# A change to a kernel

A Trainium2 kernel in Tile for eight cores. Each change is traced through the code before it is run; then its result is given, and at the end why.

## The inputs

From the reference program:

~~~python
D_MODEL = 1024
BATCH = 1
SEQ = 1024
DEPTH = 1
N_SB_HEADS = 8
SB_HEAD_DIM = 64
SB_WIDTH = N_SB_HEADS * SB_HEAD_DIM
POOL_WINDOWS = (2, 4, 8, 16)
N_POOL_GROUPS = len(POOL_WINDOWS)
POOL_GROUP_DIM = 128
POOL_WIDTH = N_POOL_GROUPS * POOL_GROUP_DIM
MIX_WIDTH = SB_WIDTH + POOL_WIDTH
IN_PROJ_WIDTH = 3 * SB_WIDTH + POOL_WIDTH
Q_BLOCK = 128
N_EXPERT_GROUPS = 4
EXPERTS_PER_GROUP = 4
N_EXPERTS = N_EXPERT_GROUPS * EXPERTS_PER_GROUP
TOP_K_IN_GROUP = 2
EXPERT_HIDDEN = 512
DEEPNORM_ALPHA = (2.0 * DEPTH) ** 0.25
DEEPNORM_BETA = (8.0 * DEPTH) ** -0.25
LN_EPS = 1e-5
N_MOD = 6
kernel_name = "hybrid_stickbreak_pool_hmoe_deepnorm_adaln"
_drawn_inputs = setup_float32
def setup_float32(seed: int = 0) -> dict:
    key = jax.random.key(0)
    ks = jax.random.split(key, 20)
    f32 = jnp.float32
    n = lambda k, shape, s: jax.random.normal(k, shape, f32) * s
    d = D_MODEL
    w_in = n(ks[4], (DEPTH, d, IN_PROJ_WIDTH), d ** -0.5)
    v_cols = jnp.zeros((IN_PROJ_WIDTH,), f32).at[2 * SB_WIDTH:3 * SB_WIDTH].set(1.0)
    w_in = w_in * (1.0 + (DEEPNORM_BETA - 1.0) * v_cols)
    return {
        "x": n(ks[0], (BATCH, SEQ, d), 1.0),
        "c": n(ks[1], (BATCH, d), 1.0),
        "w_ada": n(ks[2], (DEPTH, d, N_MOD * d), 0.1 * d ** -0.5),
        "b_ada": n(ks[3], (DEPTH, N_MOD * d), 0.01),
        "w_in": w_in,
        "w_pool": n(ks[5], (DEPTH, N_POOL_GROUPS, POOL_GROUP_DIM, POOL_GROUP_DIM), POOL_GROUP_DIM ** -0.5),
        "pool_scale": 1.0 + n(ks[6], (DEPTH, POOL_WIDTH), 0.05),
        "w_out": n(ks[7], (DEPTH, MIX_WIDTH, d), DEEPNORM_BETA * MIX_WIDTH ** -0.5),
        "ln1_g": 1.0 + n(ks[8], (DEPTH, d), 0.02),
        "ln1_b": n(ks[9], (DEPTH, d), 0.02),
        "w_router_group": n(ks[10], (DEPTH, d, N_EXPERT_GROUPS), d ** -0.5),
        "b_router_group": n(ks[11], (DEPTH, N_EXPERT_GROUPS), 0.01),
        "w_router_expert": n(ks[12], (DEPTH, d, N_EXPERTS), d ** -0.5),
        "b_router_expert": n(ks[13], (DEPTH, N_EXPERTS), 0.01),
        "w_gate": n(ks[14], (DEPTH, N_EXPERTS, d, EXPERT_HIDDEN), d ** -0.5),
        "w_up": n(ks[15], (DEPTH, N_EXPERTS, d, EXPERT_HIDDEN), DEEPNORM_BETA * d ** -0.5),
        "w_down": n(ks[16], (DEPTH, N_EXPERTS, EXPERT_HIDDEN, d), DEEPNORM_BETA * EXPERT_HIDDEN ** -0.5),
        "ln2_g": 1.0 + n(ks[17], (DEPTH, d), 0.02),
        "ln2_b": n(ks[18], (DEPTH, d), 0.02),
    }
def setup_float32(seed=0):
    import zlib
    import numpy as np
    out = dict(_drawn_inputs(seed))
    spreads = {}
    factors = {'b_ada': 6.167,
     'pool_scale': 3.402,
     'ln1_g': 24.574,
     'ln1_b': 23.372,
     'b_router_group': 200.0,
     'b_router_expert': 200.0,
     'ln2_g': 23.757,
     'ln2_b': 23.998,
     'w_router_expert': 19.226,
     'w_router_group': 6.523,
     'w_gate': 5.814,
     'w_up': 5.431,
     'w_down': 5.434}
    for name, (base, spread) in spreads.items():
        noise = np.random.default_rng([zlib.crc32(name.encode()), seed]).standard_normal(out[name].shape)
        drawn = base * np.exp(spread * noise) if base else spread * noise
        out[name] = __import__('jax').numpy.asarray(drawn.astype(out[name].dtype))
    for name, factor in factors.items():
        out[name] = (out[name] * factor).astype(out[name].dtype)
    return out
def setup_inputs():
    return {k: jnp.asarray(v).astype(jnp.bfloat16) for k, v in setup_float32(0).items()}
~~~

## The kernel

This version passes the check below. Lines that stand in the diff are not repeated here, as marked.

~~~python
import numpy as np
import concourse.bass as bass
from concourse import mybir
F32 = mybir.dt.float32
F16 = mybir.dt.float16
BF = mybir.dt.bfloat16
U32 = mybir.dt.uint32
ACT = mybir.ActivationFunctionType
OP = mybir.AluOpType
AX = mybir.AxisListType
ALPHA = 2.0 ** 0.25
EPS = 1e-5
GROUPS = [list(range(8))]
CAP = 40
def input_shard_spec():
# ... lines 16 to 23 stand in the diff
    for g, w in enumerate((2, 4, 8, 16)):
        for t in range(128):
            for s in range(128):
                if 0 <= t - s < w:
                    b[g, s, 0, t] = 1.0 / w
                    b[g, s, 2, t] = 1.0 / min(t + 1, w)
                if 0 <= t + 128 - s < w:
                    b[g, s, 1, t] = 1.0 / w
            b[g, t, 0, t] -= 1.0
            b[g, t, 2, t] -= 1.0
    return b.astype(np.float16)
def kernel(tc, ins, outs):
    from contextlib import ExitStack
    nc = tc.nc
    V, S, T, G, SY = nc.vector, nc.scalar, nc.tensor, nc.gpsimd, nc.sync
    pid = nc.partition_id()
    idx = np.arange(128)
    poolc = nc.inline_tensor(_pool_consts(), name="poolc")
    tri_np = np.zeros((128, 5, 128), np.float16)
    tri_np[:, 0, :] = -1.0 * (idx[:, None] >= idx[None, :])
    tri_np[:, 1, :] = -1.0
    tri_np[:, 2, :] = np.eye(128)
    tri_np[:, 3, :] = (idx[:, None] <= idx[None, :])
    tri_np[:, 4, :] = -30000.0 * (idx[:, None] >= idx[None, :])
    tric = nc.inline_tensor(tri_np, name="tric")
    eyec = nc.inline_tensor(np.eye(128, dtype=np.float32), name="eyec")
    iotac = nc.inline_tensor(np.tile(np.arange(1, CAP + 1, dtype=np.float16)[None, :], (128, 16)), name="iotac")
    misc_np = np.zeros((128, 16), np.float32)
    misc_np[:, 0:16] = np.arange(16)[None, :]
    miscc = nc.inline_tensor(misc_np, name="miscc")
    with ExitStack() as ctx:
        ep = ctx.enter_context
        cst = ep(tc.tile_pool(name="cst", bufs=1))
        wk = ep(tc.tile_pool(name="wk", bufs=2))
        big = ep(tc.tile_pool(name="big", bufs=1))
        psA = ep(tc.tile_pool(name="psA", bufs=6, space=bass.MemoryType.PSUM))
        psO = ep(tc.tile_pool(name="psO", bufs=2, space=bass.MemoryType.PSUM))
        def pst(name, shape=(128, 512), dt=F32):
# ... lines 62 to 89 stand in the diff
        G.memset(warm[:], 1.0)
        G.tensor_tensor(warm[:, 0:1], warm[:, 0:1], half[:, 0:1], OP.pow)
        def stats(srcs, nm, eps):
            s6 = cst.tile([128, len(srcs), 6], F32, name=nm + "s")
            mvx = cst.tile([128, 2], F32, name=nm + "m")
            rr = cst.tile([128, 1], F32, name=nm + "r")
            for h, a in enumerate(srcs):
                V.bn_stats(s6[:, h, :], a)
            V.bn_aggr(mvx[:], s6[:])
            V.tensor_scalar(rr[:], mvx[:, 1:2], eps, None, OP.add)
            G.tensor_tensor(rr[:], rr[:], half[:, 0:1], OP.pow)
            return mvx[:, 0:1], rr[:, 0:1]
        mu0, rr0 = stats([xo[:, 0:512], xo[:, 512:1024]], "l0", EPS)
        xn = big.tile([128, 1024], F16, name="xn", tag="xn")
        xT = big.tile([128, 8, 128], F16, name="xT", tag="xT")
        xg = [big.tile([128, 8, 4, 128], F16, name="xg%d" % h, tag="xg%d" % h) for h in range(2)]
        for h in range(2):
            V.tensor_scalar(xn[:, h * 512:(h + 1) * 512], xo[:, h * 512:(h + 1) * 512], mu0, rr0, OP.subtract, OP.mult)
            pt = pst("pt", (128, 4, 128), F16)
            for i in range(4):
# ... lines 110 to 155 stand in the diff
            if k % 3 < 2:
                V.tensor_scalar(ws[:, k], win[:, k].rearrange("p s c -> p (s c)"), sc1[:, k:k + 1], None, OP.mult)
# ... lines 158 to 176 stand in the diff
        for kh in range(2):
            for h in range(2):
                for i in range(4):
                    k = kh * 4 + i
                    T.matmul(pq[h][:], ws[:, k, 0:128], xg[kh][:, 4 * h:4 * h + 4, i, :], start=(k == 0), stop=(k == 7))
        for h in range(2):
# ... lines 183 to 195 stand in the diff
        for h in range(2):
            for kb in range(4 * h + 4):
                offs[kb, h] = n0 - max(kb * 128, h * 512)
                n0 += (h + 1) * 512 - max(kb * 128, h * 512)
        offs2, n0 = {}, 0
        for h in range(2):
            for kb in range(4 * h + 3):
                a = max((kb + 1) * 128, h * 512)
                offs2[kb, h] = n0 - a
                n0 += (h + 1) * 512 - a
        def sp(kb, h, a, e):
            o = offs[kb, h]
            return spt[:, o + a:o + e]
        def ss(kb, h, a, e):
            o = offs2[kb, h]
            return sst[:, o + a:o + e]
        def rng(kb, h):
            lo = kb * 128
            return lo, max(lo, h * 512), (h + 1) * 512
        def logits(pz, kb, h, last):
            lo, a, e = rng(kb, h)
            o = h * 512
            dg = lo >= h * 512
# ... lines 219 to 226 stand in the diff
                S.activation(sp(kb, h, a, e), pz[:, a - h * 512:], ACT.Softplus)
                if kb > 0:
                    if lo >= h * 512:
                        V.tensor_copy(ss(kb - 1, h, a, a + 128), sp(kb, h, a, a + 128))
                        if a + 128 < e:
                            V.tensor_tensor(ss(kb - 1, h, a + 128, e), ss(kb, h, a + 128, e), sp(kb, h, a + 128, e), OP.add)
                    else:
                        V.tensor_tensor(ss(kb - 1, h, a, e), ss(kb, h, a, e), sp(kb, h, a, e), OP.add)
        po = [psO.tile([128, 512], F32, name="po%d" % h, tag="o") for h in range(2)]
        def att(h):
            o = h * 512
            for kb in range(4 * h + 4):
                lo, a, e = rng(kb, h)
                pz = pst("pz2")
                logits(pz, kb, h, False)
                a2 = a + 128 if lo >= o else a
                T.matmul(pz[:, a - o:], tri[:, 0, :], sp(kb, h, a, e), start=False, stop=(a2 >= e))
                if a2 < e:
                    T.matmul(pz[:, a2 - o:], tri[:, 1, :], ss(kb, h, a2, e), start=False, stop=True)
# ... lines 246 to 279 stand in the diff
        iot = cst.tile([128, 16, CAP], F16, name="iot")
        msc = cst.tile([128, 16], F32, name="msc")
        eye32 = cst.tile([128, 128], F32, name="eye32")
        wg = big.tile([128, 2, 8, 512], BF, name="wg")
# ... lines 284 to 292 stand in the diff
        SY.dma_start(out=wr[:, :, 0:4], in_=ins["w_router_group"][0].rearrange("(k p) n -> p k n", p=128))
        SY.dma_start(out=wr[:, :, 4:20], in_=ins["w_router_expert"][0].rearrange("(k p) n -> p k n", p=128))
        SY.dma_start(out=br[:, 0:4], in_=ins["b_router_group"][0:1, :].to_broadcast([128, 4]))
        SY.dma_start(out=br[:, 4:20], in_=ins["b_router_expert"][0:1, :].to_broadcast([128, 16]))
        SY.dma_start(out=iot[:].rearrange("p a b -> p (a b)"), in_=iotac[:, :])
        SY.dma_start(out=msc[:], in_=miscc[:, :])
        SY.dma_start(out=eye32[:], in_=eyec[:, :])
        for x in range(2):
# ... lines 301 to 337 stand in the diff
            sl = slice(h * 512, (h + 1) * 512)
            V.scalar_tensor_tensor(x1[:, sl], pmix[h][:], mu, lnr[:, 0, sl], OP.subtract, OP.mult)
            V.scalar_tensor_tensor(x1[:, sl], x1[:, sl], rr, lnr[:, 1, sl], OP.mult, OP.add)
        mu2, rr2 = stats([x1[:, 0:512], x1[:, 512:1024]], "l2", EPS)
        xn32 = big.tile([128, 1024], F32, name="xn32")
        xn16 = big.tile([128, 1024], F16, name="xn16", tag="xn")
        xnT = big.tile([128, 8, 128], F32, name="xnT", tag="ws")
        nmr = cst.tile([128, 1], F32, name="nmr")
        V.scalar_tensor_tensor(nmr[:], mu2, -1.0, rr2, OP.mult, OP.mult)
        for h in range(2):
            sl = slice(h * 512, (h + 1) * 512)
            V.tensor_scalar(xn32[:, sl], x1[:, sl], mu2, rr2, OP.subtract, OP.mult)
            S.activation(xn16[:, sl], x1[:, sl], ACT.Identity, bias=nmr[:], scale=rr2)
            pt = pst("ptr", (128, 4, 128))
            for i in range(4):
                k = h * 4 + i
                T.transpose(pt[:, i, :], xn32[:, k * 128:(k + 1) * 128], eye32[:])
            V.tensor_copy(xnT[:, h * 4:(h + 1) * 4], pt[:])
        pl = pst("pl", (128, 20))
        for k in range(8):
            T.matmul(pl[:], xnT[:, k, :], wrm[:, k, :], start=(k == 0), stop=(k == 7))
        lg = cst.tile([128, 20], F32, name="lg")
        V.tensor_tensor(lg[:], pl[:], brr[:], OP.add)
        gm = cst.tile([128, 4], F32, name="gm")
        gs = cst.tile([128, 8], F32, name="gs")
        g8 = cst.tile([128, 8], F32, name="g8")
        V.memset(g8[:], -3.0e38)
        V.tensor_copy(g8[:, 0:4], lg[:, 0:4])
        gv = cst.tile([128, 8], F32, name="gv")
        gi = cst.tile([128, 8], U32, name="gi")
        V.max(gv[:], g8[:])
        V.max_index(gi[:], gv[:], g8[:])
        V.tensor_scalar(gs[:, 1:2], gv[:, 0:1], -1.0, None, OP.mult)
        S.activation(gm[:], lg[:, 0:4], ACT.Exp, bias=gs[:, 1:2], accum_out=gs[:, 2:3])
        gif = cst.tile([128, 8], F32, name="gif")
        V.tensor_copy(gif[:], gi[:])
        pen = cst.tile([128, 4], F32, name="pen")
        V.tensor_scalar(pen[:], msc[:, 0:4], gif[:, 0:1], -3.0e38, OP.not_equal, OP.mult)
        em = cst.tile([128, 16], F32, name="em")
        V.tensor_tensor(em[:].rearrange("p (g j) -> p g j", g=4), lg[:, 4:20].rearrange("p (g j) -> p g j", g=4), pen[:].unsqueeze(2).to_broadcast([128, 4, 4]), OP.add)
        ev = cst.tile([128, 8], F32, name="ev")
        ei = cst.tile([128, 8], U32, name="ei")
        V.max(ev[:], em[:])
        V.max_index(ei[:], ev[:], em[:])
        eif = cst.tile([128, 8], F32, name="eif")
        V.tensor_copy(eif[:], ei[:])
        c1 = cst.tile([128, 16], F32, name="c1")
        c2 = cst.tile([128, 16], F32, name="c2")
        sel = cst.tile([128, 16], F16, name="sel")
        V.tensor_scalar(c1[:], msc[:, 0:16], eif[:, 0:1], None, OP.is_equal)
        V.tensor_scalar(c2[:], msc[:, 0:16], eif[:, 1:2], None, OP.is_equal)
        V.tensor_tensor(sel[:], c1[:], c2[:], OP.add)
        prk = pst("prk", (128, 16))
        T.matmul(prk[:], tri[:, 3, :], sel[:], start=True, stop=True)
        rk = cst.tile([128, 16], F16, name="rk")
        V.tensor_tensor(rk[:], prk[:], sel[:], OP.mult)
        oh = big.tile([128, 16, CAP], F16, name="oh")
        for x in range(2):
            V.tensor_tensor(oh[:, 8 * x:8 * x + 8], iot[:, 0:8], rk[:, 8 * x:8 * x + 8].unsqueeze(2).to_broadcast([128, 8, CAP]), OP.is_equal)
        eSt = big.tile([128, 2, 8, 8, CAP], F16, name="eS", tag="D")
        eS = [eSt[:, x] for x in range(2)]
        eR = [big.tile([128, 8, 8, CAP], F16, name="eR%d" % x, tag="xg%d" % x) for x in range(2)]
        NS = 8 * CAP
        GR = ((0, 16), (16, 16), (32, 8))
        yr = big.tile([128, 2, 3, 1024], BF, name="yr", tag="sp")
        with tc.collective(replica_groups=GROUPS, shared_outs=[eR[0][:], eR[1][:]], sems=2) as cc:
            incs = []
            for x in range(2):
                for k in range(8):
                    pe = pst("pe", (128, 8, CAP))
                    T.matmul(pe[:], xn16[:, k * 128:(k + 1) * 128], oh[:, 8 * x:8 * x + 8, :], start=True, stop=True)
                    if k % 2:
                        V.tensor_scalar(eSt[:, x, :, k, :], pe[:], sc2[:, k:k + 1], sh2[:, k:k + 1], OP.mult, OP.add)
                    else:
                        S.activation(eSt[:, x, :, k, :], pe[:], ACT.Identity, bias=sh2[:, k:k + 1], scale=sc2[:, k:k + 1])
                incs.append(cc.remote_dma_broadcast_einops(eR[x][:].rearrange("p r k j -> p r (k j)"), eSt[:, x].rearrange("p r k j -> p r (k j)"), remote_sem=cc.sems[x], rearrange="R p S f -> S p R f"))
            for x in range(2):
                cc.wait_inc(cc.sems[x], incs[x], acquire=[eR[x][:]])
        d2 = cst.tile([128, 4], F32, name="d2")
        V.tensor_tensor(d2[:, 0:1], ev[:, 1:2], ev[:, 0:1], OP.subtract)
        S.activation(d2[:, 1:2], d2[:, 0:1], ACT.Exp)
        V.tensor_scalar(d2[:, 2:3], d2[:, 1:2], 1.0, gs[:, 2:3], OP.add, OP.mult)
        w12 = cst.tile([128, 2], F32, name="w12")
        V.reciprocal(w12[:, 0:1], d2[:, 2:3])
        V.tensor_tensor(w12[:, 1:2], w12[:, 0:1], d2[:, 1:2], OP.mult)
        wsel = cst.tile([128, 16], F16, name="wsel")
        V.tensor_scalar(c1[:], c1[:], w12[:, 0:1], None, OP.mult)
        V.scalar_tensor_tensor(wsel[:], c2[:], w12[:, 1:2], c1[:], OP.mult, OP.add)
        ohw = big.tile([128, 2, CAP, 8], F16, name="ohw")
        for x in range(2):
            G.tensor_tensor(ohw[:, x].rearrange("p j s -> p s j"), oh[:, 8 * x:8 * x + 8], wsel[:, 8 * x:8 * x + 8].unsqueeze(2).to_broadcast([128, 8, CAP]), OP.mult)
        WT = big.tile([128, 2, 3, 128], F16, name="WT")
        with tc.collective(replica_groups=GROUPS, shared_outs=[yr[:]], sems=6) as cc:
            incs = []
            for x in range(2):
                hT = big.tile([128, 4, CAP, 8], BF, name="hT%d" % x)
                for m in range(4):
                    pgt = pst("pgt", (128, 8, CAP))
                    pup = pst("pup", (128, 8, CAP))
                    for k in range(8):
                        T.matmul(pgt[:], wg[:, x, k, m * 128:(m + 1) * 128], eR[x][:, :, k, :], start=(k == 0), stop=(k == 7))
                    for k in range(8):
                        T.matmul(pup[:], wu[:, x, k, m * 128:(m + 1) * 128], eR[x][:, :, k, :], start=(k == 0), stop=(k == 7))
                    sg = wk.tile([128, 8, CAP], F32, name="sg")
                    S.activation(sg[:], pgt[:], ACT.Silu)
                    V.tensor_tensor(hT[:, m].rearrange("p j r -> p r j"), sg[:], pup[:], OP.mult)
                for g, (j0, q) in enumerate(GR):
                    M = 8 * q
                    ye = wk.tile([128, 1024], BF, name="ye%d" % g)
                    for h in range(2):
                        py = pst("py")
                        for m in range(4):
                            T.matmul(py[0:M], hT[:, m, j0:j0 + q, :].rearrange("p j r -> p (j r)"), wd[:, x, m, h * 512:(h + 1) * 512], start=(m == 0), stop=(m == 3))
                        V.tensor_tensor(ye[0:M, h * 512:(h + 1) * 512], py[0:M], grow[0:M, 1, h * 512:(h + 1) * 512], OP.mult)
                    incs.append(cc.remote_dma_broadcast_einops(yr[0:M, x, g, :], ye[0:M, :], remote_sem=cc.sems[x * 3 + g], rearrange="R (q S) f -> S (q R) f", sizes={"q": q}))
                    pw = pst("pwt", (128, 128), F16)
                    T.transpose(pw[0:M], ohw[:, x, j0:j0 + q, :].rearrange("p j s -> p (j s)"), ident16)
                    S.copy(WT[0:M, x, g, :], pw[0:M])
# ... lines 456 to 465 stand in the diff
                for h in range(2):
                    sl = slice(h * 512, (h + 1) * 512)
                    T.matmul(pc[h][:], WT[0:M, x, g, :], yr[0:M, x, g, sl], start=False, stop=(x == 1 and g == 2))
        mu3, rr3 = stats([pc[0][:], pc[1][:]], "l3", EPS / ALPHA ** 2)
        ob = big.tile([128, 1024], BF, name="ob")
        t2 = big.tile([128, 1024], F32, name="t2", tag="ss")
        for h in range(2):
            sl = slice(h * 512, (h + 1) * 512)
            V.scalar_tensor_tensor(t2[:, sl], pc[h][:], mu3, lnr[:, 2, sl], OP.subtract, OP.mult)
            V.scalar_tensor_tensor(ob[:, sl], t2[:, sl], rr3, lnr[:, 3, sl], OP.mult, OP.add)
        oa = big.tile([128, 8, 1024], BF, name="oa", tag="D")
        with tc.collective(replica_groups=GROUPS, shared_outs=[oa[:]], sems=1) as cc:
            (recv,) = cc.sems
            inc = cc.remote_dma_broadcast_einops(oa[:], ob[:], remote_sem=recv, repeat="R p f -> S p R f")
            cc.wait_inc(recv, inc, acquire=[oa[:]])
        SY.dma_start(out=outs[0][0].rearrange("(r p) f -> p r f", p=128), in_=oa[:])
~~~

## The check

Each version is built for the chip and then run in the instruction-level simulator with its race detector on. The run must end, and the outputs must be finite and agree with the reference within bounds. A version can fail by a data race, a semaphore race, a deadlock, NaN or inf, wrong values, a read of memory that it has not written, or a refusal by the build. The simulator fills memory that was never written with NaN and refuses most reads of bytes that still belong to an earlier tile. Tile gives a tile its slot at its first write; tiles of one tag take their slots in the order in which the code first writes them, while other ready work may be reordered; a deadlock over slots is found when the kernel is built.

## Change 1, to the kernel above

~~~diff
--- before.py
+++ after.py
@@ -16,8 +16,8 @@
     ax = ("core_a", "core_b", "hbm")
     return {
         "x": (None, ax, None),
-        "w_ada": (None, None, ax),
-        "b_ada": (None, ax),
+        "c": (None, ax),
+        "w_ada": (None, ax, None),
     }
 def _pool_consts():
     b = np.zeros((4, 128, 3, 128), np.float32)
@@ -62,28 +62,21 @@
             return psA.tile(list(shape), dt, name=name, tag="a")
         xo = big.tile([128, 1024], BF, name="xo")
         SY.dma_start(out=xo[:], in_=ins["x"][0])
-        cT = cst.tile([128, 8], BF, name="cT")
-        S.dma_start(out=cT[:], in_=ins["c"].rearrange("a (k p) -> p (a k)", p=128))
         tri = cst.tile([128, 5, 128], F16, name="tri")
         S.dma_start(out=tri[:], in_=tric[:, :, :])
-        wada = big.tile([128, 8, 768], BF, name="wada", tag="D")
-        for h in range(2):
-            SY.dma_start(out=wada[:, h * 4:(h + 1) * 4], in_=ins["w_ada"][0, h * 512:(h + 1) * 512].rearrange("(k p) n -> p k n", p=128))
-        bada = cst.tile([128, 6], BF, name="bada")
-        S.dma_start(out=bada[:], in_=ins["b_ada"].rearrange("a (t p) -> p (a t)", p=128))
+        cT = cst.tile([128, 1], BF, name="cT")
+        S.dma_start(out=cT[:], in_=ins["c"].rearrange("a p -> p a"))
+        wada = big.tile([128, 6144], BF, name="wada", tag="D")
+        SY.dma_start(out=wada[:, 0:2048], in_=ins["w_ada"][0, :, 0:2048])
+        bad = cst.tile([48, 128], BF, name="bad")
+        S.dma_start(out=bad[:], in_=ins["b_ada"].rearrange("a (t p) -> (a t) p", p=128))
         win = big.tile([128, 8, 4, 64], BF, name="win", tag="win")
         wsrc = ins["w_in"][0].rearrange("(k p) (s c) -> p k s c", p=128, c=512)
         for s in range(4):
             SY.dma_start(out=win[:, :, s, :], in_=wsrc[:, :, s, bass.ds(pid * 64, 64)])
-        wbot = big.tile([128, 4, 1024], BF, name="wbot", tag="wb")
-        SY.dma_start(out=wbot[:], in_=ins["w_out"][0, 512:1024, :].rearrange("(g p) n -> p g n", p=128))
-        wpl = cst.tile([128, 4, 128], BF, name="wpl")
-        SY.dma_start(out=wpl[:], in_=ins["w_pool"][0].rearrange("g c e -> c g e"))
-        psc = cst.tile([128, 4], BF, name="psc")
-        SY.dma_start(out=psc[:], in_=ins["pool_scale"].rearrange("a (g e) -> e (a g)", e=128))
-        bm = cst.tile([128, 3, 128], F16, name="bm")
-        SY.dma_start(out=bm[:], in_=poolc[bass.ds(pid // 2, 1), :, :, :].rearrange("o p a b -> p (o a) b"))
         ident16 = tri[:, 2, :]
+        idb = cst.tile([128, 128], BF, name="idb")
+        G.tensor_copy(idb[:], ident16)
         half = cst.tile([128, 8], F32, name="half")
         G.memset(half[:], -0.5)
         warm = cst.tile([128, 8], F32, name="warm")
@@ -110,46 +103,52 @@
                 k = h * 4 + i
                 T.transpose(pt[:, i, :], xn[:, k * 128:(k + 1) * 128], ident16)
             V.tensor_copy(xT[:, h * 4:(h + 1) * 4], pt[:])
-        cs = cst.tile([128, 8], F16, name="cs")
+        cs = cst.tile([128, 1], F16, name="cs")
         S.activation(cs[:], cT[:], ACT.Silu)
-        mymod = cst.tile([128, 6], F32, name="mymod")
-        mods = cst.tile([128, 8, 6], F32, name="mods")
-        with tc.collective(replica_groups=GROUPS, shared_outs=[xg[0][:], xg[1][:], mods[:]], sems=3) as cc:
-            r0, r1, r2 = cc.sems
+        pbd = pst("pbd", (128, 48), BF)
+        T.transpose(pbd[:], bad[:], idb[0:48, 0:48])
+        bsc = cst.tile([128, 48], F32, name="bsc")
+        V.tensor_scalar(bsc[:], pbd[:], 0.125, None, OP.mult)
+        mym = cst.tile([128, 48], F32, name="mym")
+        modA = cst.tile([128, 8, 16], F32, name="modA")
+        modB = cst.tile([128, 8, 32], F32, name="modB")
+        mp = cst.tile([128, 48], F32, name="mp")
+        def matvec(t0, t1):
+            pm = pst("pm")
+            for t in range(t0, t1):
+                T.matmul(pm[:, t:t + 1], wada[:, t * 128:(t + 1) * 128], cs[:, 0:1], start=True, stop=True)
+            V.tensor_tensor(mym[:, t0:t1], pm[:, t0:t1], bsc[:, t0:t1], OP.add)
+        wbot = big.tile([128, 4, 1024], BF, name="wbot", tag="wb")
+        wtop = big.tile([128, 4, 1024], BF, name="wtop")
+        wpl = cst.tile([64, 8, 128], BF, name="wpl")
+        psc = cst.tile([128, 4], BF, name="psc")
+        psc32 = cst.tile([128, 4], F32, name="psc32")
+        bm = cst.tile([128, 3, 128], F16, name="bm")
+        with tc.collective(replica_groups=GROUPS, shared_outs=[xg[0][:], xg[1][:], modA[:], modB[:]], sems=4) as cc:
+            rA, r0, r1, rB = cc.sems
+            matvec(0, 16)
+            iA = cc.remote_dma_broadcast_einops(modA[:], mym[:, 0:16], remote_sem=rA, repeat="R p f -> S p R f")
             i0 = cc.remote_dma_broadcast_einops(xg[0][:].rearrange("p r k t -> p r (k t)"), xT[:, 0:4].rearrange("p k t -> p (k t)"), remote_sem=r0, repeat="R p f -> S p R f")
             i1 = cc.remote_dma_broadcast_einops(xg[1][:].rearrange("p r k t -> p r (k t)"), xT[:, 4:8].rearrange("p k t -> p (k t)"), remote_sem=r1, repeat="R p f -> S p R f")
-            pm = pst("pm")
-            for t in range(6):
-                for k in range(8):
-                    T.matmul(pm[:, t:t + 1], wada[:, k, t * 128:(t + 1) * 128], cs[:, k:k + 1], start=(k == 0), stop=(k == 7))
-            V.tensor_tensor(mymod[:], pm[:, 0:6], bada[:], OP.add)
-            i2 = cc.remote_dma_broadcast_einops(mods[:], mymod[:], remote_sem=r2, repeat="R p f -> S p R f")
-            cc.wait_inc(r2, i2, acquire=[mods[:]])
+            cc.wait_inc(rA, iA, acquire=[modA[:]])
+            for t in (wada[0:1, 2048:2049], wbot[0:1, 0, 0:1], wtop[0:1, 0, 0:1], wpl[0:1, 0, 0:1], bm[0:1, 0, 0:1]):
+                G.tensor_copy(t, modA[0:1, 0, 0:1])
+            SY.dma_start(out=wada[:, 2048:], in_=ins["w_ada"][0, :, 2048:])
+            SY.dma_start(out=bm[:], in_=poolc[bass.ds(pid // 2, 1), :, :, :].rearrange("o p a b -> p (o a) b"))
+            SY.dma_start(out=wpl[:], in_=ins["w_pool"][0].rearrange("g (h c) e -> c (g h) e", c=64))
+            SY.dma_start(out=psc[:], in_=ins["pool_scale"].rearrange("a (g e) -> e (a g)", e=128))
+            SY.dma_start(out=wbot[:], in_=ins["w_out"][0, 512:1024, :].rearrange("(g p) n -> p g n", p=128))
+            for r in range(8):
+                SY.dma_start(out=wtop[16 * r:16 * r + 16], in_=ins["w_out"][0, 64 * r:64 * r + 64, :].rearrange("(h q) n -> q h n", q=16))
+            V.tensor_reduce(mp[:, 0:16], modA[:].rearrange("p r t -> p t r"), AX.X, OP.add)
             cc.wait_inc(r0, i0, acquire=[xg[0][:]])
             cc.wait_inc(r1, i1, acquire=[xg[1][:]])
-        wo = big.tile([128, 8, 1024], F16, name="wo")
-        wpl16 = cst.tile([128, 4, 128], F16, name="wpl16")
-        wplT = cst.tile([128, 4, 128], F16, name="wplT")
-        psc32 = cst.tile([128, 4], F32, name="psc32")
-        V.tensor_copy(wpl16[:], wpl[:])
-        V.tensor_copy(psc32[:], psc[:])
-        for g in range(4):
-            pw = pst("pw", (128, 128), F16)
-            T.transpose(pw[:], wpl16[:, g, :], ident16)
-            V.tensor_scalar(wplT[:, g, :], pw[:], psc32[:, g:g + 1], None, OP.mult)
-        for r in range(8):
-            for h in range(2):
-                pw = pst("pw2")
-                T.matmul(pw[64:128, :], wplT[:, r // 2, (r % 2) * 64:(r % 2) * 64 + 64], wbot[:, r // 2, h * 512:(h + 1) * 512], start=True, stop=True)
-                if h:
-                    S.copy(wo[64:128, r, h * 512:(h + 1) * 512], pw[64:128, :])
-                else:
-                    V.tensor_copy(wo[64:128, r, h * 512:(h + 1) * 512], pw[64:128, :])
-        m48 = mods[:].rearrange("p r t -> p (r t)")
-        mp = cst.tile([128, 48], F32, name="mp")
-        V.tensor_scalar(mp[:, 8:16], m48[:, 8:16], 1.0, None, OP.add)
+            matvec(16, 48)
+            iB = cc.remote_dma_broadcast_einops(modB[:], mym[:, 16:48], remote_sem=rB, repeat="R p f -> S p R f")
+            cc.wait_inc(rB, iB, acquire=[modB[:]])
+        V.tensor_scalar(mp[:, 8:16], mp[:, 8:16], 1.0, None, OP.add)
         sh16 = cst.tile([128, 8], F16, name="sh16")
-        V.tensor_copy(sh16[:], m48[:, 0:8])
+        V.tensor_copy(sh16[:], mp[:, 0:8])
         sc1 = mp[:, 8:16]
         ws = big.tile([128, 8, 256], F16, name="ws", tag="ws")
         for k in range(8):
@@ -158,19 +157,12 @@
             else:
                 S.activation(ws[:, k], win[:, k].rearrange("p s c -> p (s c)"), ACT.Copy, scale=sc1[:, k:k + 1])
         pb = pst("pb")
-        for k in range(8):
-            T.matmul(pb[:, 0:1], win[:, k, 0:2, :].rearrange("p s c -> p (s c)"), sh16[:, k:k + 1], start=(k == 0), stop=(k == 7))
-        for k in range(8):
-            T.matmul(pb[0:1, 128:256], sh16[:, k:k + 1], win[:, k, 2:4, :].rearrange("p s c -> p (s c)"), start=(k == 0), stop=(k == 7))
-        bqk = cst.tile([128, 1], F32, name="bqk")
-        V.tensor_copy(bqk[:], pb[:, 0:1])
-        brow = cst.tile([1, 128], F16, name="brow")
-        V.tensor_copy(brow[:], pb[0:1, 128:256])
-        V.tensor_copy(mp[:, 0:8], m48[:, 0:8])
-        V.tensor_scalar(mp[:, 16:24], m48[:, 16:24], 1.0, None, OP.add)
-        V.tensor_copy(mp[:, 24:32], m48[:, 24:32])
-        V.tensor_scalar(mp[:, 32:48], m48[:, 32:48], 1.0, None, OP.add)
-        gt1, sh2, sc2, gt2 = [mp[:, 8 * s:8 * s + 8] for s in (2, 3, 4, 5)]
+        for j in range(2):
+            for k in range(8):
+                T.matmul(pb[:, j:j + 1], win[:, k, 2 * j:2 * j + 2, :].rearrange("p s c -> p (s c)"), sh16[:, k:k + 1], start=(k == 0), stop=(k == 7))
+        bqk = cst.tile([128, 2], F32, name="bqk")
+        V.tensor_copy(bqk[:], pb[:, 0:2])
+        S.activation(warm[:, 1:2], warm[:, 0:1], ACT.Softplus)
         qT = big.tile([64, 1024], F16, name="qT")
         kT = big.tile([64, 1024], F16, name="kT")
         pq = [pst("pq%d" % h) for h in range(2)]
@@ -183,13 +175,16 @@
             V.tensor_scalar(qT[:, h * 512:(h + 1) * 512], pq[h][0:64], bqk[0:64, 0:1], 0.125, OP.add, OP.mult)
             S.activation(kT[:, h * 512:(h + 1) * 512], pq[h][64:128], ACT.Identity, bias=bqk[64:128, 0:1])
         vp = big.tile([128, 8, 128], F16, name="vp")
+        vpT = big.tile([128, 1024], F16, name="vpT")
         def proj_vp(h):
-            pv = pst("pv", (128, 4, 128))
+            pv = pst("pv")
+            for k in range(8):
+                T.matmul(pv[:], ws[:, k, 128:256], xg[k // 4][:, 4 * h:4 * h + 4, k % 4, :], start=(k == 0), stop=(k == 7))
+            V.tensor_scalar(vpT[:, h * 512:(h + 1) * 512], pv[:], bqk[:, 1:2], None, OP.add)
+            pt = pst("ptv", (128, 4, 128), F16)
             for i in range(4):
-                for k in range(8):
-                    T.matmul(pv[:, i, :], xg[k // 4][:, h * 4 + i, k % 4, :], ws[:, k, 128:256], start=(k == 0), stop=False)
-                T.matmul(pv[:, i, :], tri[0:1, 3, :], brow[0:1, :], start=False, stop=True)
-            V.tensor_copy(vp[:, h * 4:(h + 1) * 4, :], pv[:])
+                T.transpose(pt[:, i, :], vpT[:, h * 512 + i * 128:h * 512 + (i + 1) * 128], ident16)
+            V.tensor_copy(vp[:, h * 4:(h + 1) * 4, :], pt[:])
         spt = big.tile([128, 4608], F16, name="spt", tag="sp")
         sst = big.tile([128, 3584], F16, name="sst", tag="ss")
         offs, n0 = {}, 0
@@ -219,8 +214,8 @@
             T.matmul(pz[:, a - o:], kT[:, lo:lo + 128], qT[:, a:e], start=True, stop=(last and not dg))
             if dg:
                 T.matmul(pz[:, a - o:a - o + 128], ident16, tri[:, 4, :], start=False, stop=last)
-        def soft(h):
-            for kb in range(4 * h + 3, -1, -1):
+        def soft(h, kbs):
+            for kb in kbs:
                 lo, a, e = rng(kb, h)
                 pz = pst("pz")
                 logits(pz, kb, h, True)
@@ -246,34 +241,73 @@
                 at = wk.tile([128, 512], F16, name="at")
                 S.activation(at[:, a - o:], pz[:, a - o:], ACT.Exp)
                 T.matmul(po[h][0:64, a - o:], vp[:, kb, 0:64], at[:, a - o:], start=(kb == 0), stop=(kb == 4 * h + 3))
-        snd = big.tile([128, 1024], F16, name="snd", tag="xT")
+        snd = big.tile([64, 8, 128], F16, name="snd", tag="xT")
+        sndp = big.tile([64, 8, 128], F16, name="sndp")
         def pool(h):
             pp = pst("pp")
             for i in range(4):
                 b = h * 4 + i
-                o = pp[64:128, i * 128:(i + 1) * 128]
+                o = pp[0:64, i * 128:(i + 1) * 128]
                 if b == 0:
                     T.matmul(o, vp[:, 0, 64:128], bm[:, 2, :], start=True, stop=True)
                 else:
                     T.matmul(o, vp[:, b, 64:128], bm[:, 0, :], start=True, stop=False)
                     T.matmul(o, vp[:, b - 1, 64:128], bm[:, 1, :], start=False, stop=True)
-            V.tensor_copy(snd[64:128, h * 512:(h + 1) * 512], pp[64:128])
-        soft(0)
-        soft(1)
+            V.tensor_copy(sndp[:, h * 4:(h + 1) * 4].rearrange("p s t -> p (s t)"), pp[0:64])
+        soft(0, (3, 2, 1, 0))
         proj_vp(0)
+        soft(1, (7, 6, 5, 4))
         proj_vp(1)
+        soft(1, (3, 2, 1, 0))
         pool(0)
         pool(1)
         att(0)
-        V.tensor_copy(snd[0:64, 0:512], po[0][0:64])
+        V.tensor_copy(snd[:, 0:4].rearrange("p s t -> p (s t)"), po[0][0:64])
+        rcvp = big.tile([64, 8, 128], F16, name="rcvp")
+        with tc.collective(replica_groups=GROUPS, shared_outs=[rcvp[:]], sems=1) as cc:
+            (recv,) = cc.sems
+            inc = cc.remote_dma_broadcast_einops(rcvp[:], sndp[:], remote_sem=recv, rearrange="R p S f -> S p R f")
+            cc.wait_inc(recv, inc, acquire=[rcvp[:]])
+        V.tensor_reduce(mp[:, 16:48], modB[:].rearrange("p r t -> p t r"), AX.X, OP.add)
+        V.tensor_scalar(mp[:, 16:24], mp[:, 16:24], 1.0, None, OP.add)
+        V.tensor_scalar(mp[:, 32:48], mp[:, 32:48], 1.0, None, OP.add)
+        gt1, sh2, sc2, gt2 = [mp[:, 8 * s:8 * s + 8] for s in (2, 3, 4, 5)]
+        grow = big.tile([128, 2, 1024], F16, name="grow")
+        def build_grow(j, col):
+            for h in range(2):
+                pg = pst("pg")
+                for i in range(4):
+                    k = h * 4 + i
+                    dg = wk.tile([128, 128], F16, name="dg")
+                    V.tensor_scalar(dg[:], ident16, col[:, k:k + 1], -1.0 / ALPHA, OP.mult, OP.mult)
+                    T.matmul(pg[:, i * 128:(i + 1) * 128], tri[:, 1, :], dg[:], start=True, stop=True)
+                V.tensor_copy(grow[:, j, h * 512:(h + 1) * 512], pg[:])
+        wbg = big.tile([128, 4, 1024], F16, name="wbg")
+        wtg = big.tile([128, 4, 1024], F16, name="wtg")
+        build_grow(0, gt1)
+        V.tensor_tensor(wbg[:], wbot[:], grow[:, 0:1, :].to_broadcast([128, 4, 1024]), OP.mult)
         att(1)
-        V.tensor_copy(snd[0:64, 512:1024], po[1][0:64])
-        rcv = big.tile([128, 8, 128], F16, name="rcv")
+        V.tensor_tensor(wtg[:], wtop[:], grow[:, 0:1, :].to_broadcast([128, 4, 1024]), OP.mult)
+        V.tensor_copy(psc32[:], psc[:])
+        V.tensor_copy(snd[:, 4:8].rearrange("p s t -> p (s t)"), po[1][0:64])
+        rcv = big.tile([128, 4, 128], F16, name="rcv")
         with tc.collective(replica_groups=GROUPS, shared_outs=[rcv[:]], sems=1) as cc:
             (recv,) = cc.sems
-            inc = cc.remote_dma_broadcast_einops(rcv[:], snd[:].rearrange("p (s f) -> p s f", s=8), remote_sem=recv, rearrange="R p S f -> S p R f")
+            inc = cc.remote_dma_broadcast_einops(rcv[:], snd[:], remote_sem=recv, rearrange="R (h q) S f -> S (R q) h f", sizes={"q": 16})
             cc.wait_inc(recv, inc, acquire=[rcv[:]])
-        wtop = big.tile([64, 8, 1024], BF, name="wtop", tag="D")
+        pmt = pst("pmt", (128, 4, 128))
+        mT = big.tile([128, 4, 128], F16, name="mT")
+        for g in range(4):
+            for u in range(2):
+                T.matmul(pmt[:, g, :], wpl[:, 2 * g + u, :], rcvp[:, 2 * g + u, :], start=(u == 0), stop=(u == 1))
+        for g in range(4):
+            V.tensor_scalar(mT[:, g, :], pmt[:, g, :], psc32[:, g:g + 1], None, OP.mult)
+        pmix = [pst("pmix") for h in range(2)]
+        for h in range(2):
+            sl = slice(h * 512, (h + 1) * 512)
+            T.matmul(pmix[h][:], idb[:], xo[:, sl], start=True, stop=False)
+            for g in range(4):
+                T.matmul(pmix[h][:], mT[:, g, :], wbg[:, g, sl], start=False, stop=False)
         wr = cst.tile([128, 8, 20], BF, name="wr")
         br = cst.tile([128, 20], BF, name="br")
         lnr = big.tile([128, 4, 1024], BF, name="lnr", tag="wb")
@@ -284,9 +318,8 @@
         wu = big.tile([128, 2, 8, 512], BF, name="wu")
         wd = big.tile([128, 2, 4, 1024], BF, name="wd")
         gate = bqk[0:1, 0:1]
-        for t in (wtop[0:1, 0, 0:1], wg[0:1, 0, 0, 0:1], wu[0:1, 0, 0, 0:1], wd[0:1, 0, 0, 0:1], wg[0:1, 1, 0, 0:1], wu[0:1, 1, 0, 0:1], wd[0:1, 1, 0, 0:1], lnr[0:1, 0, 0:1]):
+        for t in (wg[0:1, 0, 0, 0:1], wu[0:1, 0, 0, 0:1], wd[0:1, 0, 0, 0:1], wg[0:1, 1, 0, 0:1], wu[0:1, 1, 0, 0:1], wd[0:1, 1, 0, 0:1], lnr[0:1, 0, 0:1]):
             G.tensor_copy(t, gate)
-        SY.dma_start(out=wtop[:], in_=ins["w_out"][0, 0:512, :].rearrange("(r p) n -> p r n", p=64))
         SY.dma_start(out=lnr[:, 0, :], in_=ins["ln1_g"][0:1, :].to_broadcast([128, 1024]))
         for j, n in enumerate(("ln1_b", "ln2_g", "ln2_b")):
             SY.dma_start(out=lnr[:, j + 1, :], in_=ins[n][0:1, :].to_broadcast([128, 1024]))
@@ -301,37 +334,22 @@
             SY.dma_start(out=wg[:, x], in_=ins["w_gate"][0, bass.ds(pid + 8 * x, 1)].rearrange("o (k p) n -> p (o k) n", p=128))
             SY.dma_start(out=wu[:, x], in_=ins["w_up"][0, bass.ds(pid + 8 * x, 1)].rearrange("o (k p) n -> p (o k) n", p=128))
             SY.dma_start(out=wd[:, x], in_=ins["w_down"][0, bass.ds(pid + 8 * x, 1)].rearrange("o (k p) n -> p (o k) n", p=128))
-        grow = big.tile([128, 2, 1024], F16, name="grow")
-        for j, col in enumerate((gt1, gt2)):
-            for h in range(2):
-                pg = pst("pg")
-                for i in range(4):
-                    k = h * 4 + i
-                    dg = wk.tile([128, 128], F16, name="dg")
-                    V.tensor_scalar(dg[:], ident16, col[:, k:k + 1], -1.0 / ALPHA, OP.mult, OP.mult)
-                    T.matmul(pg[:, i * 128:(i + 1) * 128], tri[:, 1, :], dg[:], start=True, stop=True)
-                V.tensor_copy(grow[:, j, h * 512:(h + 1) * 512], pg[:])
-        V.tensor_tensor(wo[64:128], wo[64:128], grow[64:128, 0:1, :].to_broadcast([64, 8, 1024]), OP.mult)
-        V.tensor_tensor(wo[0:64], wtop[:], grow[0:64, 0:1, :].to_broadcast([64, 8, 1024]), OP.mult)
-        idb = cst.tile([128, 128], BF, name="idb")
-        V.tensor_copy(idb[:], ident16)
+        build_grow(1, gt2)
         wr32 = cst.tile([128, 8, 20], F32, name="wr32")
         wrm = cst.tile([128, 8, 20], F32, name="wrm")
         V.tensor_copy(wr32[:], wr[:])
         V.tensor_tensor(wrm[:], wr32[:], sc2.unsqueeze(2).to_broadcast([128, 8, 20]), OP.mult)
-        shb = cst.tile([128, 8, 128], F32, name="shb", tag="shb")
+        shb = cst.tile([128, 8, 128], F32, name="shb")
         V.tensor_copy(shb[:], sh2.unsqueeze(2).to_broadcast([128, 8, 128]))
         pbr = pst("pbr", (128, 20))
         for k in range(8):
             T.matmul(pbr[:], shb[:, k, :], wr32[:, k, :], start=(k == 0), stop=(k == 7))
         brr = cst.tile([128, 20], F32, name="brr")
         V.tensor_tensor(brr[:], pbr[:], br[:], OP.add)
-        pmix = [pst("pmix") for h in range(2)]
         for h in range(2):
             sl = slice(h * 512, (h + 1) * 512)
-            T.matmul(pmix[h][:], idb[:], xo[:, sl], start=True, stop=False)
-            for r in range(8):
-                T.matmul(pmix[h][:], rcv[:, r, :], wo[:, r, sl], start=False, stop=(r == 7))
+            for r in range(4):
+                T.matmul(pmix[h][:], rcv[:, r, :], wtg[:, r, sl], start=False, stop=(r == 3))
         mu, rr = stats([pmix[0][:], pmix[1][:]], "l1", EPS / ALPHA ** 2)
         x1 = big.tile([128, 1024], F32, name="x1", tag="win")
         for h in range(2):
@@ -456,10 +474,13 @@
             for i in range(6):
                 M = 8 * GR[i % 3][1]
                 cc.wait_inc(cc.sems[i], incs[i], acquire=[yr[0:M, i // 3, i % 3, :]])
+        eyex = cst.tile([128, 128], F32, name="eyex")
+        G.tensor_copy(eyex[:, 0:1], eSt[:, 1, 0, 0, 0:1])
+        G.tensor_copy(eyex[:], eye32[:])
         pc = [psO.tile([128, 512], F32, name="pc%d" % h, tag="o") for h in range(2)]
         for h in range(2):
             sl = slice(h * 512, (h + 1) * 512)
-            T.matmul(pc[h][:], eye32[:], x1[:, sl], start=True, stop=False)
+            T.matmul(pc[h][:], eyex[:], x1[:, sl], start=True, stop=False)
         for x in range(2):
             for g in range(3):
                 M = 8 * GR[g][1]
~~~

### Trace

1. Hunks in order.
   - Sharding: `c` and `w_ada` are split over the contraction; `b_ada` is whole.
   - Loads: `cT` [128,1], `wada` [128,6144] (tag "D"), `bad` [48,128], `idb` moved up.
   - Modulation: `pbd`, `bsc`, `mym`, `modA`, `modB`; one collective with four semaphores; gated loads of `wbot`, `wtop`, `wpl`, `bm`; the `wo` fold is removed.
   - Bias: `pb` columns 0 and 1, `bqk` [128,2], one Softplus on `warm`.
   - `proj_vp`: transposed projection through `vpT`. `soft` takes a list.
   - Pool: output on partitions 0 to 63, `sndp`, and its own collective into `rcvp`. `snd` and `rcv` are reshaped.
   - Mix: `pmt`, `mT`, `wbg`, `wtg`, early `pmix`.
   - `wtop` leaves tag "D"; `build_grow` is split; `eyex` is new.

2. Do the partial modulations sum correctly? Each core holds 128 rows of `w_ada` and 128 values of `c`. `matvec` writes `pm[:, t:t + 1]` with K=128, start and stop both true. For t=0, 15 and 47 the weight columns are 0:128, 1920:2048 and 6016:6144. Each core adds `bsc`, which is 0.125 times the bias, so eight cores give the bias once. `modA` "p r t -> p t r" reduced over r gives tiles 0 to 15, which are shift 1 and scale 1. `modB` gives 16 to 47, matching `mp[:, 16:48]`. The 1.0 is added at 8:16, 16:24 and 32:48, as before. Closed.

3. Is the `bad` transpose legal? Input is [48,128] BF, identity `idb[0:48, 0:48]` BF, output [128,48] BF in PSUM. The Trainium skill's PSUM page says 2-byte transposes write aligned pairs; the count 48 is even with unit step. `idb` is written by `G.tensor_copy(idb[:], ident16)` from SBUF to SBUF. VectorE may read BF from PSUM. Closed.

4. Can the second part of `wada` be read early? The first `matvec` reads columns 0:2048 only. `G.tensor_copy` writes column 2048, then the DMA writes 2048:6144, and `matvec(16, 48)` reads from 2048. Tile orders each pair. The two writes of `mym` are disjoint, 0:16 and 16:48, so the first broadcast's source stays intact. Closed.

5. Semaphores: rA, r0, r1 and rB each carry one broadcast and one wait with its own increment. Broadcast B is issued after the waits for A, r0 and r1. Every core sends all three before waiting, so no core waits for something that a peer sends only after the same wait. No cycle.

6. The gates write one element of `wbot`, `wtop`, `wpl` and `bm`. The `wtop` gate touches partition 0 only, so the DMAs for r=1 to 7 may run early. That is timing only, since partitions 16r to 16r+15 for r=0, 4 and 7 are 0:16, 64:80 and 112:128, which cover the tile. `psc` and `wpl` are wholly written by their DMAs. `wpl` is "c (g h) e", whose g and h strides merge into eight slots.

7. `pb`: the j=0 group finishes before j=1 starts. The second start clears bits, not data, so column 0 survives. `bqk[:, 1:2]` holds the v and pool biases by channel, and `vpT` has channels on partitions, so the scalar fits. Four transposes return [token, channel] into `vp`; each is 128 wide. Closed.

8. `soft(1, (7, 6, 5, 4))` and then `(3, 2, 1, 0)` keep the descending order, so `ss(kb, ...)` is written at kb+1 before kb uses it. `att` follows all of them. `pool` uses columns 64:128 of `vp` as weights and writes `pp[0:64]`. Closed.

9. Pool path. `rcvp[:, R]` holds source R, channels 64R to 64R+63. For g=0, u=0 and 1 use slots 0 and 1; for g=3, slots 6 and 7. Each pair closes before the next start in the `pmt` bank. `mT` is scaled by `psc32` per output channel, whose copy from `psc` stands earlier in the code. Rows of `wbg` are 512+128g+p, matching g and e. Closed.

10. Attention mapping. `snd` row h*16+q of core R goes to `rcv[R*16+q, h]`. `wtop` at partition 16r+q, slot h, holds row 64r+16h+q. They agree for R=0, h=0 (row 0), R=3, h=2 (from row 224) and R=7, h=3 (from row 496). Does the source split "(h q)" break a DMA rule? The DMA page warns against a non-leading dim that steps partitions. The einops helper's own lowering is not printed, and the passing code also splits partitions there. This stays a residual risk.

11. PSUM slots: `pmt`, then two `pmix` banks held across `pg` and `pbr`, leaving four of six "a" slots cycling. All their inputs come from earlier code, and no later tile is needed to free an earlier one. In each `pmix`, the identity matmul starts, four pool terms and four attention terms follow, and stop falls at r=3. No other matmul starts in these banks. Closed.

12. Space, in bytes per partition. `big`: small tiles and activations up to `kT` 67584 (tag "D" counted at `oa`'s 16384), `vp` and `vpT` 4096, "sp" 12288, "ss" 7168, `sndp` and `rcvp` 4096, `grow` 4096, `wbg` and `wtg` 16384, `rcv` and `mT` 2048, `wg`, `wu` and `wd` 49152, `xn32` 4096, `oh`, `ohw` and `WT` 4096, two `hT` 5120, `ob` 2048: 182272. `wk` doubled with three `ye`: 17408. `cst` is about 16512. The sum is 216192 against about 212,800 if every name is its own slot. If loop tiles share by variable name, as Tile's stated default has it, one `hT` (−2560), one `ye` pair (−8192) and shared `stats` tiles (−384) give 205056, which fits by about 7.7 KiB. The lines name these tiles without a tag, so the sum turns on the builder's rule for `name=`. This is the main risk.

13. `eyex`: `G.tensor_copy(eyex[:, 0:1], eSt[:, 1, 0, 0, 0:1])` reads written F16, and the second copy overwrites all columns from `eye32`. The read precedes `oa` on tag "D", so `oa` waits for its release. `lnr` on "wb" waits for the multiply reading `wbot`; `snd` on "xT" waits for the broadcast reading `xT`. Closed.

14. Weighing: arithmetic, ordering, semaphores and banks close. A refusal for space is possible but not certain, with the partition-splitting broadcast next. The riskiest new access is `rcv[:]`, closed by `cc.wait_inc(recv, inc, acquire=[rcv[:]])` and the matching `wtop` layout. The forecast is a pass, with space as the main doubt.

Verdict before the run: it passes the check (chance of passing: 60 in 100).

### Result

The version was refused by the build.

~~~text
ValueError: Not enough space for pool "big" with 178 kb per partition, max_allocated=0 in MemoryType.SB. There was 174.71875 kb per partition left
Pool allocated at kernel.py:66
~~~

## Trying a fix

Step 12's sum for `big`, 182272 bytes, is the message's 178 kb exactly, so `hT0` and `hT1` do not share. The 174.71875 kb left are 178912 bytes. A repair must free 3360; `xn32` (4096) can reuse `wbg`, whose last reader is `pmix`.

~~~diff
--- before.py
+++ after.py
@@ -283,5 +283,5 @@
                     T.matmul(pg[:, i * 128:(i + 1) * 128], tri[:, 1, :], dg[:], start=True, stop=True)
                 V.tensor_copy(grow[:, j, h * 512:(h + 1) * 512], pg[:])
-        wbg = big.tile([128, 4, 1024], F16, name="wbg")
+        wbg = big.tile([128, 4, 1024], F16, name="wbg", tag="wbg")
         wtg = big.tile([128, 4, 1024], F16, name="wtg")
         build_grow(0, gt1)
@@ -358,5 +358,5 @@
             V.scalar_tensor_tensor(x1[:, sl], x1[:, sl], rr, lnr[:, 1, sl], OP.mult, OP.add)
         mu2, rr2 = stats([x1[:, 0:512], x1[:, 512:1024]], "l2", EPS)
-        xn32 = big.tile([128, 1024], F32, name="xn32")
+        xn32 = big.tile([128, 1024], F32, name="xn32", tag="wbg")
         xn16 = big.tile([128, 1024], F16, name="xn16", tag="xn")
         xnT = big.tile([128, 8, 128], F32, name="xnT", tag="ws")
~~~

`big` falls to 178176 bytes, or 174 kb, leaving 736 bytes spare. `xn32` is first written after `x1`, which needs the finished `pmix` sums, so every read of `wbg` already precedes it and no slot cycle arises. The refusal came before any run, so a second fault may show: the `snd` broadcast splits its source partitions as "(h q)" and puts `h` on a free dim of `rcv`. That is the main remaining risk. Chance of passing: 77 in 100.

The patched version passed the check.

The run confirms that the space refusal is gone and that nothing else fails in the check; the patched version was not run on a chip. The "(h q)" split that the forecast named as its main risk passed too. The patch cures the fault for the check and keeps every part of the change. It gives up no overlap, since `xn32` already depends on `pmix`. `wtg`, whose last readers are also `pmix` matmuls, could have lent its slot instead.

## Why change 1 failed

The rule comes from the message, whose total is reached only when tiles with different `name=` and no tag each keep a slot for the whole kernel. Before the change the pool came to 164 KiB and fitted. The change adds 31744 bytes of new slots and frees 17408, from `wo` and half of `rcv`. Moving `wtop` off tag "D" frees nothing, because `oa` keeps that slot at 16384.

On a chip. The build refuses this version, so no program exists and nothing reaches a chip.

The trace in hindsight. Step 12 went wrong after a correct sum. Its full total of 216192 already exceeded the usable space of about 212,800. It then subtracted 11136 bytes on the reading that `hT = big.tile([128, 4, CAP, 8], BF, name="hT%d" % x)`, the `ye%d` tiles and the `stats` tiles share slots by variable name. That was assumed over explicit `name=` arguments.

The printed code pointed the other way: tiles of different names that are meant to share carry a tag, as in `name="po%d" % h, tag="o"` and `tag="a"` inside `pst`, while `hT%d` and `ye%d` receive distinct names and none. The literal sum should have stood as the forecast. Its `cst` and `wk` figure, 33920, agrees with the message if about 208 KiB is usable.

Step 10's residual risk, the split of source partitions, did not come true: the patched version keeps it and passes the check.

Step 5 also treats `wait_inc` as holding later sends. By default it executes nothing and holds this core's later accesses to the buffers in `acquire=`. Broadcast B comes after A's count because the gate reads `modA` before the second `wada` load, which `matvec(16, 48)` needs; the waits for r0 and r1 do not hold it.

To carry over. When a change gives tiles slots of their own, add up all the pools of that memory that are open together, each slot times its `bufs`, with every distinct `name=` that has no tag as a separate slot, and take an overrun in that sum as a refusal unless an explicit shared tag or `offset=` removes it.
